# A change to a kernel

A Trainium2 kernel in raw Bass. Each change is traced through the code before it is run; then its result is given, and at the end why.

## The inputs

From the reference program:

~~~python
D_MODEL = 1024
BATCH = 1
SEQ = 256
DEPTH = 2
N_MIXERS = 2
N_MAMBA = (DEPTH + 1) // 2
N_MOBA = DEPTH // 2
SSM_EXPAND = 2
SSM_D_INNER = SSM_EXPAND * D_MODEL
SSM_HEAD_DIM = 64
SSM_HEADS = SSM_D_INNER // SSM_HEAD_DIM
SSM_GROUPS = 8
SSM_HEADS_PER_GROUP = SSM_HEADS // SSM_GROUPS
SSM_STATE = 128
SSM_CONV = 4
SSM_CHUNK = 256
SSM_CONV_DIM = SSM_D_INNER + 2 * SSM_GROUPS * SSM_STATE
SSM_IN_DIM = SSM_D_INNER + SSM_CONV_DIM + SSM_HEADS
ATTN_HEAD_DIM = 64
ATTN_HEADS = D_MODEL // ATTN_HEAD_DIM
MOBA_BLOCK = 256
MOBA_TOPK = 3
MOBA_Q_CHUNK = 16
ALIBI_MAX_BIAS = 8.0
D_FF = 2816
RMS_EPS = 1e-6
N_CONV_LAYERS = (DEPTH + N_MIXERS - 1) // N_MIXERS
N_NSA_LAYERS = DEPTH // N_MIXERS
CONV_WIDTH = 31
N_HEADS = 16
HEAD_DIM = 64
N_KV = 4
GROUP = N_HEADS // N_KV
ROT_DIM = HEAD_DIM // 4
ROPE_THETA = 500000.0
CMP_LEN = 32
CMP_STRIDE = 16
CMP_HIDDEN = 256
SEL_LEN = 64
SEL_TOPK = 16
WINDOW = 512
Q_BLOCK = 128
FFN_CONV_WIDTH = 3
EPS = 1e-6
PROJ_COLS = sum(PROJ_SIZES)
def setup_inputs(seed=0):
    out = dict(first_inputs(seed))
    for name, value in second_inputs(seed + 1).items():
        if name != "x":
            out[name + "_2"] = value
    return out
def setup_inputs(seed=0):
    import zlib
    import numpy as np
    out = dict(_drawn_inputs(seed))
    spreads = {}
    factors = {'ssm_conv_b': 6.036,
     'ssm_d': 4.882,
     'ssm_norm_w': 2.967,
     'conv_b_pw1_2': 3.838,
     'conv_ln_b_2': 4.021,
     'nsa_q_norm_2': 8.0,
     'nsa_kc_norm_2': 8.0,
     'nsa_ks_norm_2': 8.0,
     'nsa_kw_norm_2': 8.0,
     'nsa_pe_k_2': 8.0,
     'ffn_b_dw_2': 4.318}
    for name, (base, spread) in spreads.items():
        noise = np.random.default_rng([zlib.crc32(name.encode()), seed]).standard_normal(out[name].shape)
        drawn = base * np.exp(spread * noise) if base else spread * noise
        out[name] = __import__('jax').numpy.asarray(drawn.astype(out[name].dtype))
    for name, factor in factors.items():
        out[name] = (out[name] * factor).astype(out[name].dtype)
    return out
~~~

## The kernel

This version passes the check below. Parts that the changes do not touch are left out, as marked.

~~~python
from contextlib import ExitStack
import numpy as np
import concourse.bass as bass
from concourse import mybir
F32 = mybir.dt.float32
BF16 = mybir.dt.bfloat16
F32R = mybir.dt.float32r
ALU = mybir.AluOpType
ACT = mybir.ActivationFunctionType
AX_X = mybir.AxisListType.X
P = 128
L = 256
D = 1024
KD = D // P
# ... lines 15 to 17 left out
INNER = 2048
# ... lines 19 to 25 left out
NCMP = 15
# ... lines 27 to 36 left out
AT_SLOT = {}
SLOTS = 0
for _name, _n in LAYERS:
    AT_SLOT[_name] = SLOTS
# ... lines 41 to 52 left out
NSMALL = KD * SH + KD * 48 + 4 * HD
# ... lines 54 to 84 left out
        for half in (0, 8):
# ... lines 86 to 103 left out
def build(nc, x_in, vec_in, small_in, con_in, mod_in, w_in, out):
    with ExitStack() as ctx:
        def sb(name, shape, dt=F32):
            return ctx.enter_context(nc.sbuf_tensor(name, shape, dt))
        def sem(name):
            return ctx.enter_context(nc.semaphore(name))
# ... lines 110 to 114 left out
        small = sb("small", [P, NSMALL])
# ... lines 116 to 119 left out
        X = sb("X", [P, KD, L])
        h_at = nc.sbuf_base
        H = sb("H", [P, KD, L])
        rstd = sb("rstd", [P, 2 * L])
        rtok = sb("rtok", [P, 2])
        modv = sb("modv", [P, 24])
        modsc = sb("modsc", [P, KD])
# ... lines 127 to 146 left out
        H_hi = rounded("H_hi", 10 * L, KD, L)
        H_lo = nc.alloc_sbuf_tensor_at("H_lo", [P, KD, L], F32R, offset=h_at)
# ... lines 149 to 193 left out
        stat = ctx.enter_context(nc.psum_tensor("stat", [P, 512], F32))
# ... lines 195 to 197 left out
        def v1(name, col=0, n=1):
            return vec[:, VEC[name] + col:VEC[name] + col + n]
# ... lines 200 to 202 left out
        vec_landed, con_landed, small_landed, x_landed = (sem(s) for s in (
            "vec_landed", "con_landed", "small_landed", "x_landed"))
# ... lines 205 to 209 left out
        modvec_ready = sem("modvec_ready")
# ... lines 211 to 219 left out
        xn_ready = sem("xn_ready")
        h_ready = sem("h_ready")
# ... lines 222 to 228 left out
        raw_ready = sem("raw_ready")
# ... lines 230 to 258 left out
        NSA_HEADS = [(j // 4 * 2 + half) * 4 + j % 4 for j in range(KD) for half in (0, 1)]
# ... lines 260 to 271 left out
        def _(sp):
            sp.dma_start(vec[:, :], vec_in).then_inc(vec_landed, 16)
            def load_mod(n, m, wait):
                if wait is not None:
                    sp.wait_ge(mod_used, wait)
                sp.dma_start(mring[:, n % MRING, :, :], mod_in[m]).then_inc(mod_landed[n % MRING], 16)
            for n in range(MRING):
                load_mod(n, n, None)
            sp.dma_start(X[:, :, :], x_in).then_inc(x_landed, 16)
            sp.dma_start(con[:, :], con_in).then_inc(con_landed, 16)
            sp.dma_start(small[:, :], small_in).then_inc(small_landed, 16)
            for n in range(MRING, MSLOTS):
                load_mod(n, n, n - MRING + 1)
            for j in range(RING):
                sp.dma_start(ring[:, j, :], w_in[j]).then_inc(slot_landed[j], 16)
            MIX = (NMOD - 1) * MSLOTS // MRING
            with sp.Fori(1, MIX + 1) as it:
                for j in range(RING):
                    sp.wait_ge(slot_done, (it - 1) * RING + j + 1)
                    sp.dma_start(ring[:, j, :], w_in[it * RING + j]).then_inc(slot_landed[j], 16)
                for j in range(MRING):
                    load_mod(j, it * MRING + (MSLOTS - MRING) + j, it * MRING + (MSLOTS - 2 * MRING) + j + 1)
            with sp.Fori(MIX + 1, SLOTS // RING) as it:
                for j in range(RING):
                    sp.wait_ge(slot_done, (it - 1) * RING + j + 1)
                    sp.dma_start(ring[:, j, :], w_in[it * RING + j]).then_inc(slot_landed[j], 16)
            sp.wait_ge(x_ready, XR["end"])
            sp.dma_start(out, X[:, :, :]).then_inc(out_stored, 16)
            sp.wait_ge(out_stored, 16)
        @block.gpsimd
        def _(pool):
# ... lines 303 to 305 left out
            def fold(m, it):
                n0 = m * MSLOTS
                for i in range(MSLOTS):
# ... lines 309 to 311 left out
                    for e in range(2):
                        k = 2 * kp + e
                        w = mring[:, i % MRING, e, :]
                        if k == 0:
                            order.link(pool.tensor_tensor(dst, w, cact[:, k:k + 1].to_broadcast([P, D]), ALU.mult))
                        else:
                            order.link(pool.tensor_tensor(modprod[:, :], w, cact[:, k:k + 1].to_broadcast([P, D]), ALU.mult))
                            ins = pool.tensor_tensor(dst, dst, modprod[:, :], ALU.add)
# ... lines 320 to 332 left out
        def _(pe):
            state = dict(h=0, free=0, sq=0, mod=0, misc=0, split=0, hid=0, rcp=0)
# ... lines 335 to 338 left out
            def reduce_mod():
                m = state["mod"]
                pe.wait_ge(mod_used, MSLOTS * (m + 1))
                for j in range(24):
                    ins = mm(misc[:, j:j + 1], modacc[:, m % 2, j * P:(j + 1) * P], ones[:, 0:1],
                             start=True, stop=True, skip_group_check=True)
                ins.then_inc(mod_reduced, 1)
                state["mod"] += 1
            def sum_tiles(src, n):
                for m in range(n):
                    state["sq"] += 1
                    pe.wait_ge(sq_ready, state["sq"])
                    for tt in range(2):
                        ins = mm(stat[:, tt:tt + 1], src[:, m, tt * P:(tt + 1) * P], ones[:, 0:1],
                                 start=(m == 0 and tt == 0), stop=(m == n - 1), skip_group_check=True)
                ins.then_inc(stat_ready, 1)
                state["rcp"] += 1
                pe.wait_ge(rcp_ready, state["rcp"])
                for tt in range(2):
# ... lines 358 to 366 stand in the diff
                for k in range(KD):
                    if first:
                        state["h"] += 1
                        pe.wait_ge(h_ready, state["h"])
                    for e in range(2):
                        ins = mm(bank[:, e * L:(e + 1) * L], w[:, k * L + e * P:k * L + (e + 1) * P], src[:, k, :],
                                 start=(k == 0 and e == 0), stop=(k == KD - 1), skip_group_check=True)
                ins.then_inc(slot_done, 1)
            def three(dst, w, cols, x_hi, x_lo, start, stop):
                hi, lo = w_hi[w][:, cols], w_lo[w][:, cols]
# ... lines 377 to 383 stand in the diff
                def gate_up(s, it=0):
                    f = hidden_tile(s)
                    pe.wait_ge(split_ready, s0 + s + 1 + it * 6)
                    if f >= 2:
                        pe.wait_ge(pair_free, f0 + f - 1 + it * 4)
                    for k in range(KD):
                        if s == 0:
                            state["h"] += 1
                            pe.wait_ge(h_ready, state["h"])
                        for e in range(2):
                            ins = three(up[:, f % 2, e * L:(e + 1) * L], s % 3,
                                        slice(k * L + e * P, k * L + (e + 1) * P), H_hi[:, k, :], H_lo[:, k, :],
                                        start=(k == 0 and e == 0), stop=(k == KD - 1))
                    ins.then_inc(slot_done, 1)
                def down(s, p, it=0, last=False):
                    pe.wait_ge(split_ready, s0 + s + 1 + it * 6)
                    pe.wait_ge(hid_ready, f0h + 2 * p + 2 + it * 4)
                    for m in range(KD):
                        for e in range(2):
                            h = (2 * p + e) % 4
                            ins = three(acc_t(m), s % 3, slice((e * KD + m) * P, (e * KD + m + 1) * P),
                                        hid_hi[:, h, :], hid_lo[:, h, :], start=False, stop=False)
                        if last and m % 2 and m < KD - 1:
                            ins.then_inc(down_ready, 1)
                    ins.then_inc(slot_done, 1)
                f0h = state["hid"]
                gate_up(0)
                gate_up(1)
                with pe.Fori(0, ROUNDS) as it:
                    for s in (2, 5):
# ... lines 414 to 419 stand in the diff
                state["split"] += FSLOTS
            def project_out(n0, src):
                for j in range(4):
                    w = landed(n0 + j)
                    for k in range(KD):
                        if j == 0:
                            state["h"] += 1
                            pe.wait_ge(h_ready, state["h"])
# ... lines 428 to 437 left out
            def ssm(n0):
                pe.wait_ge(small_landed, 16)
                wdt = small[:, 0:KD * SH].rearrange("p (k n) -> p k n", k=KD)
                for k in range(KD):
                    state["h"] += 1
                    pe.wait_ge(h_ready, state["h"])
                    ins = mm(misc[0:SH, 0:L], wdt[:, k, :], H[:, k, :], start=(k == 0), stop=(k == KD - 1),
# ... lines 445 to 447 left out
                pair(n0, up[:, 0, :], H)
                pair(n0 + 1, up[:, 1, :], H)
                for n in range(2, RING):
                    pe.wait_ge(pair_free, f0 + n - 1)
                    pair(n0 + n, up[:, n % 2, :], H)
                with pe.Fori(0, 3) as it:
                    for n in range(RING, 2 * RING):
                        pe.wait_ge(pair_free, f0 + n - 1 + it * RING)
                        pair(n0 + n, up[:, n % 2, :], H, it)
# ... lines 457 to 507 left out
                    mm(bc[:, P:L], dta_hi[:, 1, h:h + 1].to_broadcast([P, P]), tri_r[:, L:TRI], start=False,
                       stop=False, skip_group_check=True)
                    mm(bc[:, P:L], dta_lo[:, 1, h:h + 1].to_broadcast([P, P]), tri_r[:, L:TRI], start=False,
                       stop=True, skip_group_check=True).then_inc(bc_ready, 1)
                    if h >= 2:
                        y(h - 2)
# ... lines 514 to 519 stand in the diff
                        if m == 0:
                            state["h"] += 1
                            pe.wait_ge(h_ready, state["h"])
                        ins = mm(acc_t(m), w[:, k * P:(k + 1) * P], Z[:, k, :], start=(k == 0 and m % 2 == 0),
                                 stop=(k == KI - 1), skip_group_check=True)
                    ins.then_inc(slot_done, 1)
            def value_pairs(n0, count):
                for j in range(count):
                    pe.wait_ge(pair_free, state["free"] - 1)
                    w = landed(n0 + j)
                    for k in range(KD):
                        for tt in range(2):
                            ins = mm(up[:, state["free"] % 2, tt * L:(tt + 1) * L], H[:, k, tt * P:(tt + 1) * P],
# ... lines 533 to 536 left out
            def pairs(n0, count):
                for j in range(count):
                    if j >= 2:
                        pe.wait_ge(pair_free, state["free"] - 1)
                    pair(n0 + j, up[:, state["free"] % 2, :], H, first=(j == 0))
                    state["free"] += 1
            def attention(units, base):
                units = list(units)
                n = len(units)
                for u in range(n + 3):
# ... lines 547 to 564 left out
                    if u >= 3:
# ... lines 566 to 568 left out
                        if a["first"] and a["base"] == 0 and a["tile"] >= 2:
                            pe.wait_ge(h_ready, state["h"] + a["tile"] - 1)
                        dst = up[a["base"]:a["base"] + HD, a["tile"] % 2, 0:L]
                        v = a["vcol"]
                        if a["cmp"] is not None and a["first"]:
# ... lines 574 to 576 left out
                        mm(dst, V[:, 0, v:v + HD], PT[:, t % 2, 0:L], start=(a["first"] and a["cmp"] is None),
                           stop=False, skip_group_check=True)
                        mm(dst[:, P:L], V[:, 1, v:v + HD], PT[:, t % 2, L:TRI], start=False, stop=a["last"],
                           skip_group_check=True).then_inc(o_done, 1)
            def moba(n0):
                pairs(n0, 8)
# ... lines 583 to 588 stand in the diff
                sum_tiles_plain(CV)
                sum_tiles(H, KD)
                project_out(n0 + 8, CV)
            def sum_tiles_plain(src):
                for m in range(KD):
                    state["h"] += 1
                    pe.wait_ge(h_ready, state["h"])
                    ins = mm(stat[:, 0:L], ones[:, :], src[:, m, :], start=(m == 0), stop=(m == KD - 1),
# ... lines 597 to 603 left out
            def nsa(n0):
# ... lines 605 to 613 left out
                pe.wait_ge(con_landed, 16)
                wgl = small[:, SMALL["w_gl"]:SMALL["w_gl"] + KD * 48].rearrange("p (k n) -> p k n", k=KD)
                misc_wait()
                for k in range(KD):
                    state["h"] += 1
                    pe.wait_ge(h_ready, state["h"])
                    for tt in range(2):
                        ins = mm(misc[:, tt * 48:(tt + 1) * 48], H[:, k, tt * P:(tt + 1) * P], wgl[:, k, :],
                                 start=(k == 0 and tt == 0), stop=(k == KD - 1), skip_group_check=True)
                misc_step(ins)
                for j in range(8):
                    if j >= 2:
                        pe.wait_ge(pair_free, state["free"] - 1)
                    pair(n0 + j, up[:, state["free"] % 2, :], H)
# ... lines 628 to 631 left out
                for c, (src, second) in enumerate(((KC, "ck2"), (VC, "cv2"))):
# ... lines 633 to 638 left out
                    for m in range(2):
                        w = landed(n0 + 10 + 2 * c + m)
                        for k in range(16):
                            ins = mm(stat[:, 60 * m:60 * m + 60], w[:, k * P:(k + 1) * P], zk[:, k, :],
                                     start=(k == 0 and m == 0), stop=(k == 15), skip_group_check=True)
                        ins.then_inc(slot_done, 1)
                    w2 = small[:, SMALL[second]:SMALL[second] + 2 * HD].rearrange("p (k n) -> p k n", k=2)
                    state["h"] += 1
                    pe.wait_ge(h_ready, state["h"])
# ... lines 648 to 675 left out
                        ins = pe.transpose(up[:, g // 2, ((g % 2) * 2 + tt) * P:((g % 2) * 2 + tt + 1) * P],
                                           pc[:, tt, g * P:(g + 1) * P], ident)
                misc_step(ins)
                misc_wait()
                attention(units_nsa(), UNITS["nsa"])
# ... lines 681 to 708 stand in the diff
            state = dict(x=0, h=0, xn=0, stat=0, free=0, hid=0, silu=0, dwc=0, misc=0, aux_v=0, mod=0)
            order = Chain(act, s_done)
            def root(width):
                state["stat"] += 1
                act.wait_ge(stat_ready, state["stat"])
                act.activation(rtok[:, :], stat[:, 0:2], ACT.Sqrt, scale=1.0 / width,
                               bias=eps[:, 0:1]).then_inc(root_ready, 1)
            def norm(scale, shift=None, mod=False, dest=H, own=False, first=False, parts=False):
                for m in range(KD):
                    if own:
                        act.wait_ge(h_ready, state["h"] - KD + m + 1)
                    elif first:
                        act.wait_ge(x_landed, 16)
                    else:
                        state["x"] += 1
                        act.wait_ge(x_ready, state["x"])
                    act.activation(H[:, m, :], X[:, m, :], ACT.Square).then_inc(sq_ready, 1)
                root(D)
                if mod:
                    state["mod"] += 1
                    act.wait_ge(modvec_ready, state["mod"])
                for m in range(KD):
# ... lines 731 to 740 stand in the diff
                    ins.then_inc(raw_ready if parts else h_ready, 1)
                    state["h"] += 1
            def mod_norm(first=False, parts=False):
                norm(lambda m: modsc[:, m:m + 1], lambda m: modv[:, m:m + 1], mod=True, first=first, parts=parts)
            def high(n0, s, it=0):
# ... lines 746 to 749 left out
                act.activation(w_hi[s % 3][:, :], ring[:, n % RING, :], ACT.Copy).then_inc(hi_ready, 1)
            def ffn(n0, conv=False):
                high(n0, 2)
                def after(s, it):
                    f = hidden_tile(s)
                    if f is not None:
                        a = act_buf[:, f % 2, :]
                        if conv:
                            act.wait_ge(dwc_ready, state["dwc"] + f + 1 + it * 4)
                            act.activation(a, a, ACT.Silu).then_inc(silu_ready, 1)
                        else:
                            act.wait_ge(slot_done, n0 + s + 1 + it * 6)
                            if f >= 2:
                                act.wait_ge(hid_ready, state["hid"] + f - 1 + it * 4)
                            act.activation(a, up[:, f % 2, 0:L], ACT.Silu).then_inc(silu_ready, 1)
                    if s + 3 + 6 * (it if isinstance(it, int) else 0) < FSLOTS:
                        high(n0, s + 3, it)
                    if f is not None:
                        act.wait_ge(pair_free, state["free"] + f + 1 + it * 4)
                        if f >= 2:
                            act.wait_ge(slot_done, n0 + 3 * (f // 2) - 1 + it * 6)
                        act.activation(hid_hi[:, f % 4, :], a, ACT.Copy).then_inc(hid_hi_ready, 1)
                for s in range(2):
                    after(s, 0)
                with act.Fori(0, ROUNDS - 1) as it:
                    for s in range(2, 8):
                        after(s, it)
                for s in range(2, 8):
                    after(s, ROUNDS - 1)
                state["free"] += NF
                state["hid"] += NF
                if conv:
                    state["dwc"] += NF
# ... lines 783 to 785 left out
            def ssm(n0):
                aux_wait()
                act.activation(dts[0:SH, 1, :], dts[0:SH, 1, :], ACT.Exp).then_inc(aux_s, 1)
                act.activation(negA, v1("a_log")[0:SH, :], ACT.Exp).then_inc(aux_s, 1)
                act.wait_ge(aux_s, 2)
                act.activation(dtx[0:SH, 0, :], dts[0:SH, 1, :], ACT.Ln, bias=ones[0:SH, 0:1]).then_inc(aux_s, 1)
                f0 = state["free"]
                with act.Fori(0, 8) as it:
                    for j in range(2):
                        act.wait_ge(pair_free, f0 + 1 + j + it * 2)
                        v = XBC[:, bass.ds(it * 4 + 2 * j, 2), :]
                        act.activation(v, v, ACT.Silu).then_inc(silu_ready, 1)
                with act.Fori(0, 4) as it:
                    for j in range(2):
                        act.wait_ge(slot_done, n0 + 17 + j + it * 2)
                        act.activation(Z[:, bass.ds(it * 4 + 2 * j, 2), :], up[:, j, :].rearrange("p (a t) -> p a t", a=2),
                                       ACT.Silu).then_inc(pair_free, 1)
                state["free"] += 24 + 8
                state["silu"] += 16
                act.wait_ge(misc_used, 1)
                act.activation(tri_r[:, :], cs("tri", 0, TRI), ACT.Copy).then_inc(aux_s, 1)
                def square(m):
                    act.wait_ge(y_free, 0 + m + 1)
                    act.activation(XBC[:, m, :], Z[:, m, :], ACT.Square).then_inc(sq_ready, 1)
                for h in range(SH):
                    act.wait_ge(seg_ready, h + 1)
                    act.activation(Wd[:, h % 4, :], Wd[:, h % 4, :], ACT.Exp).then_inc(exp_ready, 1)
                    if h >= 6 and h % 2 == 0:
                        square((h - 6) // 2)
                for m in range(SH // 2 - 3, SH // 2):
                    square(m)
                root(INNER)
            def attention(units, base):
                units = list(units)
                n = len(units)
                for u in range(n + 2):
# ... lines 822 to 828 left out
                    if u >= 2:
# ... lines 830 to 833 left out
                        act.activation(PT[:, t % 2, :], acc[:, 2 + t % 2, 0:TRI], ACT.Copy).then_inc(pt_ready, 1)
            def evacuate(n, dst, scale=1.0):
                act.wait_ge(slot_done, n + 1)
                act.activation(dst, up[:, state["free"] % 2, :].rearrange("p (a t) -> p a t", a=2), ACT.Copy,
                               scale=scale).then_inc(pair_free, 1)
                state["free"] += 1
            def moba(n0):
                for j in range(4):
                    evacuate(n0 + j, Q[:, 2 * j:2 * j + 2, :], HD ** -0.5)
                for j in range(4):
                    evacuate(n0 + 4 + j, K[:, 2 * j:2 * j + 2, :])
                for j in range(4):
                    evacuate(n0 + 8 + j, V[:, :, j * L:(j + 1) * L])
                attention(units_moba(), UNITS["moba"])
                state["h"] += KD
            def conformer(n0):
                for m in range(KD):
                    act.wait_ge(slot_done, n0 + m + 1)
                    if m >= 2:
                        act.wait_ge(pair_free, state["free"] - 1)
                    act.activation(sgb[:, m % 2, :], up[:, state["free"] % 2, L:2 * L], ACT.Sigmoid,
                                   bias=v1("b_pw1", KD + m)).then_inc(silu_ready, 1)
                    state["free"] += 1
                state["h"] += KD
                state["stat"] += 1
                for m in range(KD):
                    aux_wait()
                    act.activation(H[:, m, :], CV[:, m, :], ACT.Square).then_inc(sq_ready, 1)
                root(D)
                for m in range(KD):
                    state["xn"] += 1
                    act.wait_ge(xn_ready, state["xn"])
                    act.activation(CV[:, m, :], CV[:, m, :], ACT.Silu, scale=v1("ln_g", m),
                                   bias=v1("ln_b", m)).then_inc(h_ready, 1)
                    state["h"] += 1
            def head_root(n):
                state["misc"] += 1
                act.wait_ge(misc_ready, state["misc"])
                act.activation(rstd[:, 0:n], misc[:, 0:n], ACT.Sqrt, scale=1.0 / HD,
                               bias=eps[:, 0:1]).then_inc(root_ready, 1)
            def nsa(n0):
# ... lines 875 to 890 left out
                for c in range(2):
                    state["misc"] += 1
                    act.wait_ge(slot_done, n0 + 12 + 2 * c)
                    if c == 0:
                        act.activation(hidc.rearrange("p m n -> p (m n)"), stat[:, 0:120], ACT.Silu).then_inc(h_ready, 1)
# ... lines 896 to 899 left out
                    else:
                        act.activation(hidc.rearrange("p m n -> p (m n)"), stat[:, 0:120], ACT.Silu).then_inc(aux_s, 1)
# ... lines 902 to 907 left out
            act.activation(cact[:, :], v1("c", 0, KD), ACT.Silu).then_inc(cact_ready, 1)
            act.wait_ge(setup_done, 3)
            def gated_ffn(name, first=False):
                if not first:
                    high(AT_SLOT[name], 0)
                    high(AT_SLOT[name], 1)
                mod_norm(first=first, parts=True)
                if first:
                    high(AT_SLOT[name], 0)
                    high(AT_SLOT[name], 1)
                ffn(AT_SLOT[name])
            def plain_ffn(name, i):
                high(AT_SLOT[name], 0)
                high(AT_SLOT[name], 1)
                norm(lambda m: v1("ffn_g", i * KD + m), parts=True)
                ffn(AT_SLOT[name], conv=True)
            gated_ffn("ffn0", first=True)
            mod_norm()
            ssm(AT_SLOT["ssm"])
# ... lines 927 to 930 left out
            moba(AT_SLOT["moba"])
            gated_ffn("ffn3")
            norm(lambda m: v1("final_g", m), dest=X)
            norm(lambda m: v1("mix_g", m), own=True)
            conformer(AT_SLOT["conf"])
            plain_ffn("cffn0", 0)
            norm(lambda m: v1("mix_g", KD + m))
            nsa(AT_SLOT["nsa"])
            plain_ffn("cffn1", 1)
        @block.vector
        def _(dve):
            state = dict(root=0, free=0, silu=0, misc=0, mod=0, down=0, aux_s=3, split=0, hid=0, raw=0, rcp=0)
            order = Chain(dve, v_done)
            link = order.link
            def low(n0, s, it=0):
                n = n0 + s
                dve.wait_ge(hi_ready, state["split"] + s + 1 + it * 6)
                dve.tensor_tensor(w_lo[s % 3][:, :], ring[:, n % RING, :], w_hi[s % 3][:, :].bitcast(F32),
                                  ALU.subtract).then_inc(split_ready, 1)
            def inverse_root():
                state["root"] += 1
                dve.wait_ge(root_ready, state["root"])
# ... lines 953 to 959 stand in the diff
                    link(dve.tensor_tensor(modv[:, :], misc[:, 0:24], v1("mod_b", mod * 24, 24), ALU.add))
                    link(dve.tensor_scalar(gate[:, :], modv[:, 16:24], half, None, ALU.mult))
                    dve.scalar_tensor_tensor(out=modsc[:, :], in0=modv[:, 8:16], scalar=1.0,
# ... lines 963 to 976 stand in the diff
                                                   in1=X[:, m, :], op0=ALU.mult, op1=ALU.add)
                elif how == "bias":
                    ins = dve.scalar_tensor_tensor(out=X[:, m, :], in0=acc_t(m), scalar=v1("b_pw2", m),
                                                   in1=X[:, m, :], op0=ALU.add, op1=ALU.add)
                else:
                    ins = dve.tensor_tensor(X[:, m, :], acc_t(m), X[:, m, :], ALU.add)
                ins.then_inc(x_ready, 1)
            def update_ffn(n0, how, then=None):
                if then is not None:
                    low(then, 0)
                    low(then, 1)
                for m in range(KD):
# ... lines 989 to 991 left out
                    elif m == KD - 2:
# ... lines 993 to 1001 left out
            def ffn(n0, i=None, then=None):
                low(n0, 2)
                links = 0 if i is None else 8
                def after(s, it):
                    f = hidden_tile(s)
                    if f is not None:
                        o, a = act_buf[:, f % 2, :], up[:, f % 2, 0:L]
                        if i is not None:
                            def col(name, c):
                                if f < 2:
                                    return v1(name, c + f)
# ... lines 1013 to 1016 left out
                            w = [col("ffn_dw", (3 * i + j) * NF) for j in range(3)]
                            link(dve.tensor_scalar(o, a, w[2], col("ffn_db", i * NF), ALU.mult, ALU.add))
                            link(dve.scalar_tensor_tensor(out=o[:, 1:L], in0=a[:, 0:L - 1], scalar=w[1],
                                                          in1=o[:, 1:L], op0=ALU.mult, op1=ALU.add))
                            dve.scalar_tensor_tensor(out=o[:, 2:L], in0=a[:, 0:L - 2], scalar=w[0], in1=o[:, 2:L],
                                                     op0=ALU.mult, op1=ALU.add).then_inc(dwc_ready, 1)
                        dve.wait_ge(silu_ready, state["silu"] + f + 1 + it * 4)
                        dve.tensor_tensor(o, o, up[:, f % 2, L:2 * L], ALU.mult).then_inc(pair_free, 1)
                    if s + 3 + 6 * (it if isinstance(it, int) else 0) < FSLOTS:
                        low(n0, s + 3, it)
                    if f is not None:
                        dve.wait_ge(hid_hi_ready, state["hid"] + f + 1 + it * 4)
                        dve.tensor_tensor(hid_lo[:, f % 4, :], o, hid_hi[:, f % 4, :].bitcast(F32),
                                          ALU.subtract).then_inc(hid_ready, 1)
# ... lines 1031 to 1046 left out
                update_ffn(n0, "gate" if i is None else "plain", then)
# ... lines 1048 to 1050 left out
            def ssm(n0):
# ... lines 1052 to 1054 left out
                link(dve.tensor_scalar(v, misc[0:SH, 0:L], v1("dt_bias")[0:SH, :], None, ALU.add))
                dve.scalar_tensor_tensor(out=e, in0=v, scalar=-1.0, in1=v, op0=ALU.mult,
# ... lines 1057 to 1067 left out
                dve.tensor_scalar(e, dt, negA, None, ALU.mult).then_inc(misc_used, 1)
# ... lines 1069 to 1103 left out
                dve.tensor_tensor(dta_lo[:, :, :], dtT[:, 2:4, :], dta_hi[:, :, :].bitcast(F32),
                                  ALU.subtract).then_inc(dta_ready, 1)
                for j in range(8):
                    dve.wait_ge(xt_ready, j + 1)
                    dve.tensor_tensor(
# ... lines 1109 to 1111 left out
                        ALU.mult).then_inc(pair_free, 1)
                state["free"] += 8
                def weight(h):
# ... lines 1115 to 1117 left out
                    dve.tensor_tensor(Wd[:, h % 4, :], Wd[:, h % 4, :], acc[:, 2 + (h // HPG) % 2, 0:TRI],
                                      ALU.mult).then_inc(w_ready, 1)
                def gated(m):
# ... lines 1121 to 1123 left out
                    dve.tensor_tensor(Z[:, m, :], Z[:, m, :], Yt[:, m % 2, :], ALU.mult).then_inc(y_free, 1)
                for h in range(SH):
# ... lines 1126 to 1130 left out
                    dve.scalar_tensor_tensor(out=Wd[:, h % 4, L:TRI], in0=acc[:, h % 2, P:L],
                                             scalar=acT[:, 1, h:h + 1], in1=cs("mask_sq", L, TRI), op0=ALU.subtract,
                                             op1=ALU.add).then_inc(seg_ready, 1)
# ... lines 1134 to 1141 left out
                for m in range(KI):
                    dve.scalar_tensor_tensor(out=Z[:, m, :], in0=Z[:, m, :], scalar=v1("ssm_norm", m),
                                             in1=stat[:, L:2 * L], op0=ALU.mult, op1=ALU.mult).then_inc(h_ready, 1)
                update_slots(n0 + 24, 1, "gate")
            def attention(units, base):
# ... lines 1147 to 1157 left out
                def take(t):
                    a = units[t]
                    if a["last"] and a["base"] == HD:
                        dve.wait_ge(o_done, base["u"] + t + 1)
                        dve.tensor_copy(O[:, a["tile"], :], up[:, a["tile"] % 2, 0:L]).then_inc(h_ready, 1)
                for u in range(n + 4):
                    if u < n:
# ... lines 1165 to 1168 left out
                        if a["slope"] is not None:
                            dve.scalar_tensor_tensor(out=Pb[:, b, :], in0=cs("dist", 0, TRI), scalar=a["slope"],
                                                     in1=acc[:, u % 2, 0:TRI], op0=ALU.mult,
                                                     op1=ALU.add).then_inc(mask_done, 1)
                        else:
                            dve.tensor_tensor(Pb[:, b, :], acc[:, u % 2, 0:TRI], cs("mask_qk", 0, TRI),
                                              ALU.add).then_inc(mask_done, 1)
# ... lines 1176 to 1183 left out
            def moba(n0):
                state["free"] += 12
                attention(units_moba(), UNITS["moba"])
                update_slots(n0 + 12, 2, "gate")
            def conformer(n0):
                link(dve.memset(UP[:, :, 0:30], 0.0))
                for m in range(KD):
                    state["silu"] += 1
                    dve.wait_ge(silu_ready, state["silu"])
                    dve.scalar_tensor_tensor(out=UP[:, m, 30:30 + L], in0=up[:, state["free"] % 2, 0:L],
                                             scalar=v1("b_pw1", m), in1=sgb[:, m % 2, :], op0=ALU.add,
                                             op1=ALU.mult).then_inc(pair_free, 1)
                    state["free"] += 1
                    dve.wait_ge(pair_free, state["free"])
                    link(dve.tensor_scalar(CV[:, m, :], UP[:, m, 0:L], v1("w_dw", m), v1("b_dw", m), ALU.mult, ALU.add))
                    for tap in range(1, 31):
                        ins = dve.scalar_tensor_tensor(out=CV[:, m, :], in0=UP[:, m, tap:tap + L],
                                                       scalar=v1("w_dw", tap * KD + m), in1=CV[:, m, :], op0=ALU.mult,
                                                       op1=ALU.add)
                        if tap < 30:
                            link(ins)
                        else:
                            ins.then_inc(h_ready, 1)
                state["stat"] = UNITS["stat_at_conf"] + 1
                dve.wait_ge(stat_ready, state["stat"])
                link(dve.tensor_scalar(rstd[:, L:2 * L], stat[:, 0:L], 1.0 / D, None, ALU.mult))
                for m in range(KD):
                    dve.tensor_tensor(CV[:, m, :], CV[:, m, :], rstd[:, L:2 * L], ALU.subtract).then_inc(aux_v, 1)
                inverse_root()
                for m in range(KD):
                    dve.tensor_tensor(CV[:, m, :], CV[:, m, :], stat[:, L:2 * L], ALU.mult).then_inc(xn_ready, 1)
                update_slots(n0 + 8, 2, "bias")
# ... lines 1216 to 1221 left out
            def nsa(n0):
# ... lines 1223 to 1228 left out
                for j in range(6):
# ... lines 1230 to 1239 left out
                    dve.tensor_tensor(dst, dst, rot, ALU.add).then_inc(misc_used, 1)
                state["free"] += 10
                for c, (pe_name, src) in enumerate((("pe_k", KC), ("pe_v", VC))):
# ... lines 1243 to 1260 left out
                    else:
# ... lines 1262 to 1269 left out
                        ins.then_inc(h_ready, 1)
# ... lines 1271 to 1276 left out
                for tt in range(2):
                    add = cs("cmp_add", tt * 32, tt * 32 + NCMP).unsqueeze(1).unsqueeze(1).to_broadcast([P, 2, 4, NCMP])
                    for half in range(2):
                        link(dve.tensor_tensor(
                            p3[:, tt].rearrange("p (a b r) n -> p a b r n", a=2, b=2)[:, :, half, :, 0:NCMP],
                            acc[:, 2 * tt + half, 0:L].rearrange("p (a r n) -> p a r n", a=2, n=32)[:, :, :, 0:NCMP],
                            add, ALU.add))
                    link(dve.tensor_reduce(st32[:, 0, tt * AH:(tt + 1) * AH], p3[:, tt, :, 0:NCMP], AX_X, ALU.max))
                    ins = dve.tensor_tensor(
                        p3[:, tt, :, 0:NCMP], p3[:, tt, :, 0:NCMP],
                        st32[:, 0, tt * AH:(tt + 1) * AH].unsqueeze(2).to_broadcast([P, AH, NCMP]), ALU.subtract)
# ... lines 1288 to 1292 left out
                for tt in range(2):
                    one = cs("cmp_one", tt * 32, tt * 32 + 32).unsqueeze(1).to_broadcast([P, AH, 32])
                    link(dve.tensor_tensor(p3[:, tt], p3[:, tt], one, ALU.mult))
                    link(dve.tensor_reduce(st32[:, 0, tt * AH:(tt + 1) * AH], p3[:, tt], AX_X, ALU.add))
# ... lines 1297 to 1299 left out
                link(dve.tensor_tensor(st32[:, 0, :].rearrange("p (a h) -> p a h", a=2),
                                       st32[:, 0, :].rearrange("p (a h) -> p a h", a=2), g3, ALU.mult))
                for tt in range(2):
                    ins = dve.tensor_tensor(
                        p3[:, tt], p3[:, tt],
                        st32[:, 0, tt * AH:(tt + 1) * AH].unsqueeze(2).to_broadcast([P, AH, 32]), ALU.mult)
# ... lines 1306 to 1316 left out
            for i in range(MSLOTS):
# ... lines 1318 to 1320 left out
                for e in range(2):
                    k = 2 * kp + e
                    w = mring[:, i % MRING, e, :]
                    if k == 0:
                        link(dve.tensor_scalar(dst, w, cact[:, k:k + 1], None, ALU.mult))
                        continue
                    ins = dve.scalar_tensor_tensor(out=dst, in0=w, scalar=cact[:, k:k + 1], in1=dst, op0=ALU.mult,
                                                   op1=ALU.add)
# ... lines 1329 to 1334 left out
            dve.wait_ge(con_landed, 16)
            norm(0, 0.5, parts=True)
            low(0, 0)
            low(0, 1)
            ffn(AT_SLOT["ffn0"])
            norm(1)
            ssm(AT_SLOT["ssm"])
            norm(2, 0.5, parts=True)
            ffn(AT_SLOT["ffn1"], then=AT_SLOT["ffn2"])
            norm(3, 0.5, parts=True)
            ffn(AT_SLOT["ffn2"])
            norm(4)
            moba(AT_SLOT["moba"])
            norm(5, 0.5, parts=True)
            ffn(AT_SLOT["ffn3"])
# ... lines 1350 to 1360 stand in the diff
    "moba": dict(u=0),
    "nsa": dict(u=AH),
    "misc_at_nsa": 3,
    "stat_at_conf": 9,
}
def kernel(x, c, norm_g, mod_w, mod_b, ffn_w_gate, ffn_w_up, ffn_w_down, ssm_w_in, ssm_conv_w, ssm_conv_b,
# ... lines 1367 to 1385 left out
    vecs = dict(c=cols(c), norm_g=cols(norm_g), mod_b=cols(mod_b), conv_w=cols(A(ssm_conv_w)[0, :, 0]),
                conv_b=cols(ssm_conv_b), dt_bias=pad(ssm_dt_bias), a_log=pad(ssm_a_log),
                ssm_d=cols(np.repeat(A(ssm_d)[0], HD)[None]), ssm_norm=cols(ssm_norm_w),
                final_g=cols(A(final_norm_g)[None]), mix_g=cols(mix_norm_g_2), ffn_g=cols(ffn_norm_g_2),
# ... lines 1390 to 1401 left out
    small = np.concatenate([w_in[:, :, INNER + 4096:].reshape(P, -1), nsa_in[:, :, at[7]:].reshape(P, -1),
# ... lines 1403 to 1421 left out
    heads = [(j // 4 * 2 + half) * 4 + j % 4 for j in range(KD) for half in (0, 1)]
    q_cols = np.concatenate([np.arange(h * HD, (h + 1) * HD) for h in heads])
    pw1 = ktiles(conv_w_pw1_2[0])
    stream = {
        "ffn0": swiglu(0, 0),
        "ssm": wide(w_in[:, :, INNER:INNER + 4096]) + wide(w_in[:, :, :INNER]) + wide(ktiles(ssm_w_out[0]), P),
        "ffn1": swiglu(0, 1),
        "ffn2": swiglu(1, 0),
        "moba": wide(ktiles(attn_w_qkv[0])) + wide(ktiles(attn_w_out[0])),
        "ffn3": swiglu(1, 1),
        "conf": both(pw1[:, :, :D], pw1[:, :, D:]) + wide(ktiles(conv_w_pw2_2[0])),
# ... lines 1433 to 1450 left out
~~~

## The check

Each version is built for the chip and then run in the instruction-level simulator with its race detector on. The run must end, and the outputs must be finite and agree with the reference within bounds. A version can fail by a data race, a semaphore race, a deadlock, NaN or inf, wrong values, a read of memory that it has not written, or a refusal by the build. The simulator fills memory that was never written with NaN and refuses most reads of bytes that still belong to an earlier tile.

## Change 1, to the kernel above

~~~diff
--- before.py
+++ after.py
@@ -358,9 +358,7 @@
                     ins = mm(stat[:, L + tt * P:L + (tt + 1) * P], rtok[:, tt:tt + 1].to_broadcast([P, P]), ident,
                              start=(tt == 0), stop=True, skip_group_check=True)
                 ins.then_inc(spread_ready, 1)
-            def norm(mod):
-                if mod:
-                    reduce_mod()
+            def norm():
                 sum_tiles(H, KD)
             def pair(n, bank, src, it=0, first=False, inc=True):
                 w = landed(n, it)
@@ -377,7 +375,7 @@
                 mm(dst, hi, x_hi, start=start, stop=False, skip_group_check=True)
                 mm(dst, hi, x_lo, start=False, stop=False, skip_group_check=True)
                 return mm(dst, lo, x_hi, start=False, stop=stop, skip_group_check=True)
-            def ffn():
+            def ffn(mod_next=False):
                 f0, s0 = state["free"], state["split"]
                 for b in range(4):
                     mm(acc[:, b, :], zeros[:, 0:P], zeros[:, :], start=True, stop=True, skip_group_check=True)
@@ -414,6 +412,8 @@
                         gate_up(s, it)
                         gate_up(s + 1, it)
                         down(s + 2, (s - 2) // 3, it)
+                if mod_next:
+                    reduce_mod()
                 down(FSLOTS - 1, PAIRS - 1, last=True)
                 state["free"] += NF
                 state["hid"] += NF
@@ -514,6 +514,7 @@
                 y(SH - 2)
                 y(SH - 1)
                 sum_tiles(XBC, KI)
+                reduce_mod()
                 for m in range(KD):
                     w = landed(n0 + 24 + m)
                     for k in range(KI):
@@ -583,6 +584,7 @@
                 value_pairs(n0 + 8, 4)
                 pe.wait_ge(pair_free, state["free"])
                 attention(units_moba(), UNITS["moba"])
+                reduce_mod()
                 project_out(n0 + 12, O)
             def conformer(n0):
                 pairs(n0, 8)
@@ -681,28 +683,28 @@
                 project_out(n0 + 14, O)
             pe.wait_ge(setup_done, 3)
             pe.wait_ge(con_landed, 16)
-            norm(True)
+            norm()
+            reduce_mod()
+            ffn(mod_next=True)
+            norm()
+            ssm(AT_SLOT["ssm"])
+            norm()
+            ffn(mod_next=True)
+            norm()
+            ffn(mod_next=True)
+            norm()
+            moba(AT_SLOT["moba"])
+            norm()
             ffn()
-            norm(True)
-            pe.wait_ge(con_landed, 16)
-            ssm(AT_SLOT["ssm"])
-            norm(True)
+            norm()
+            state["h"] += KD
+            norm()
+            conformer(AT_SLOT["conf"])
+            norm()
             ffn()
-            norm(True)
-            ffn()
-            norm(True)
-            moba(AT_SLOT["moba"])
-            norm(True)
-            ffn()
-            norm(False)
-            state["h"] += KD
-            norm(False)
-            conformer(AT_SLOT["conf"])
-            norm(False)
-            ffn()
-            norm(False)
+            norm()
             nsa(AT_SLOT["nsa"])
-            norm(False)
+            norm()
             ffn()
         @block.scalar
         def _(act):
@@ -731,10 +733,10 @@
                     state["xn"] += 1
                     act.wait_ge(xn_ready, state["xn"])
                     if parts and shift is None:
-                        act.activation(H_hi[:, m, :], H[:, m, :], ACT.Copy, scale=scale(m))
+                        ins = act.activation(H_hi[:, m, :], H[:, m, :], ACT.Copy)
                     elif parts:
-                        act.activation(H_hi[:, m, :], H[:, m, :], ACT.Identity, scale=scale(m), bias=shift(m))
-                    if shift is None:
+                        ins = act.activation(H_hi[:, m, :], H[:, m, :], ACT.Identity, bias=shift(m))
+                    elif shift is None:
                         ins = act.activation(dest[:, m, :], H[:, m, :], ACT.Copy, scale=scale(m))
                     else:
                         ins = act.activation(dest[:, m, :], H[:, m, :], ACT.Identity, scale=scale(m), bias=shift(m))
@@ -953,7 +955,7 @@
                 dve.reciprocal(rtok[:, :], rtok[:, :]).then_inc(rcp_ready, 1)
                 state["rcp"] += 1
                 dve.wait_ge(spread_ready, state["rcp"])
-            def norm(mod=None, half=1.0, parts=False):
+            def norm(mod=None, half=1.0, parts=False, gain=None, col=0):
                 if mod is not None:
                     state["mod"] += 1
                     dve.wait_ge(mod_reduced, state["mod"])
@@ -963,14 +965,27 @@
                                              in1=v1("norm_g", mod * KD, KD), op0=ALU.add,
                                              op1=ALU.mult).then_inc(modvec_ready, 1)
                 inverse_root()
+                if not parts:
+                    for m in range(KD):
+                        dve.tensor_tensor(H[:, m, :], X[:, m, :], stat[:, L:2 * L], ALU.mult).then_inc(xn_ready, 1)
+                    return
+                def scaled(m):
+                    sc = v1(gain, col + m) if gain else modsc[:, m:m + 1]
+                    dve.scalar_tensor_tensor(out=H[:, m, :], in0=X[:, m, :], scalar=sc, in1=stat[:, L:2 * L],
+                                             op0=ALU.mult, op1=ALU.mult).then_inc(xn_ready, 1)
+                scaled(0)
+                scaled(1)
                 for m in range(KD):
-                    dve.tensor_tensor(H[:, m, :], X[:, m, :], stat[:, L:2 * L], ALU.mult).then_inc(xn_ready, 1)
-                if parts:
-                    for m in range(KD):
-                        state["raw"] += 1
-                        dve.wait_ge(raw_ready, state["raw"])
-                        dve.tensor_tensor(H_lo[:, m, :], H[:, m, :], H_hi[:, m, :].bitcast(F32),
-                                          ALU.subtract).then_inc(h_ready, 1)
+                    state["raw"] += 1
+                    dve.wait_ge(raw_ready, state["raw"])
+                    if gain:
+                        ins = dve.tensor_tensor(H_lo[:, m, :], H[:, m, :], H_hi[:, m, :].bitcast(F32), ALU.subtract)
+                    else:
+                        ins = dve.scalar_tensor_tensor(out=H_lo[:, m, :], in0=H[:, m, :], scalar=modv[:, m:m + 1],
+                                                       in1=H_hi[:, m, :].bitcast(F32), op0=ALU.add, op1=ALU.subtract)
+                    ins.then_inc(h_ready, 1)
+                    if m + 2 < KD:
+                        scaled(m + 2)
             def update(m, how):
                 if how == "gate":
                     ins = dve.scalar_tensor_tensor(out=X[:, m, :], in0=acc_t(m), scalar=gate[:, m:m + 1],
@@ -1350,11 +1365,11 @@
             norm()
             norm()
             conformer(AT_SLOT["conf"])
-            norm(parts=True)
+            norm(parts=True, gain="ffn_g")
             ffn(AT_SLOT["cffn0"], i=0)
             norm()
             nsa(AT_SLOT["nsa"])
-            norm(parts=True)
+            norm(parts=True, gain="ffn_g", col=KD)
             ffn(AT_SLOT["cffn1"], i=1)
 XR = {"end": 10 * KD}
 UNITS = {
~~~

### Trace

1. The diff, hunk by hunk.
   - PE `norm` loses its `mod` argument and its leading `reduce_mod()`; only `sum_tiles(H, KD)` remains. Touches `misc[:, 0:24]`, `mod_used`, `mod_reduced`, `stat`, `rcp_ready`.
   - PE `ffn` gains `mod_next`, which calls `reduce_mod()` before the last `down`.
   - PE `ssm` calls `reduce_mod()` after `sum_tiles(XBC, KI)`.
   - PE `moba` calls it before `project_out`.
   - The PE main sequence is rewritten: `norm()`, `reduce_mod()`, `ffn(mod_next=True)`, and so on; a second `con_landed` wait goes.
   - ACT `norm`: with `parts`, only `H_hi` is written, without scale; the in-place write of `H` goes.
   - DVE `norm`: new `gain`, `col`; with `parts`, `H[m]` carries the scale and `H_lo` takes the shift from `modv`.
   - DVE calls pass `gain="ffn_g"`, and `col=KD` for the second.

2. Counts of `reduce_mod`. After the change: one at top level, one in ffn0, one in ssm, one each in ffn1 and ffn2, one in moba. That is 6. The printed DVE calls use mod 0 (ffn0), 1 (ssm), 2 (ffn1), 3 (ffn2), 4 (moba) and 5 (ffn3), also 6. The totals agree, and each reduce other than the first precedes its norm.

3. Can the earlier reduces starve on `mod_used`? PE needs `MSLOTS * (m + 1)`. The values of `MSLOTS`, `MRING` and `RING` are left out. `pair` runs 6 + 3 x 6 = 24 times in ssm if `RING` is 6, and three chunks of D by four k pairs give `MSLOTS` 12. The old order needed mod 5 by slot 147, and SP's iteration `it` needs `slot_done` of 6 x `it`; `MRING` 2 would need 180, so it is at least 3. With 3, mod 1 needs 24 slots and ffn0 has finished 32 at the reduce; mod 2 needs 48 against 57; mod 5 needs 120 against 143. These close, as far as the constants inferred go; Pool's remaining waits are left out.

4. The first norm, PE side. The order is now `norm()` then `reduce_mod()`. `sum_tiles(H, KD)` runs m = 0..7, each with `pe.wait_ge(sq_ready, state["sq"])` for 1..8. ACT supplies these: `mod_norm(first=True, parts=True)` waits `x_landed` and increments `sq_ready` eight times, with no mod wait before them. After m = 7, `ins.then_inc(stat_ready, 1)`. Then `state["rcp"]` becomes 1 and PE executes `pe.wait_ge(rcp_ready, state["rcp"])`, that is rcp_ready >= 1. PE's queue cannot pass that wait.

5. Who increments `rcp_ready`? The printed line is in DVE's `inverse_root`: `dve.reciprocal(rtok[:, :], rtok[:, :]).then_inc(rcp_ready, 1)`. It follows `dve.wait_ge(root_ready, state["root"])`. ACT's `root(D)` waits `stat_ready` 1 and increments `root_ready`, and so far nothing blocks it. The question is whether DVE has reached `inverse_root`.

6. DVE side. After `dve.wait_ge(con_landed, 16)` comes `norm(0, 0.5, parts=True)`. `mod` is 0, which is not None, so `state["mod"]` becomes 1 and DVE executes `dve.wait_ge(mod_reduced, state["mod"])`, that is mod_reduced >= 1. The writes of `modv`, `gate` and `modsc` follow, and only then `inverse_root()`. The diff leaves this order alone: the call stands as context after the `modvec_ready` increment.

7. Who increments `mod_reduced`? `ins.then_inc(mod_reduced, 1)` in PE's `reduce_mod`, the only printed place. Its first call is now after the `norm()` of step 4. So:
   - PE waits for rcp_ready >= 1, which DVE gives only after mod_reduced >= 1.
   - DVE waits for mod_reduced >= 1, which PE gives only after rcp_ready >= 1.
   Before the change `norm(True)` called `reduce_mod()` ahead of `sum_tiles`, so PE gave `mod_reduced` first and the cycle did not exist. Each engine has its own instruction stream, and engines meet only through semaphores, as the Trainium skill states in its architecture overview. No other engine can break the cycle.

8. Could some other increment free it? `rcp_ready` starts the count at 1 on PE (`rcp=0` in its state) and DVE's count also starts at 0, with this norm the first use. The earlier DVE block folds the modulation weights through `link` and has no root. ACT stands at `act.wait_ge(modvec_ready, 1)` after `root(D)`, and `modvec_ready` comes from DVE behind the same wait. SP stops once the ring is full, at `slot_done` 1, since PE has consumed nothing. Pool has no printed increment of either semaphore. The cycle stands on every schedule.

9. Later norms. In ffn0 `reduce_mod()` runs before `down(FSLOTS - 1, ...)`, so at DVE's `norm(1)` mod_reduced would already be 2. The same holds in ssm, ffn1, ffn2 and moba. Only the first norm is out of order.

10. The new DVE read of `modsc`. DVE writes it with `then_inc(modvec_ready, 1)` and does not wait on that before `scaled(0)`. Between them are the reciprocal and `dve.wait_ge(spread_ready, ...)`, which follows PE's `rcp_ready` wait. The Trainium skill's VectorE page warns that DRAIN does not make a same-engine read after write safe, and adds that one intervening DVE op or a semaphore removes the stale read. Here there is an intervening op plus a semaphore round trip through PE. No fault is established.

11. `H_lo` lies at `h_at`, over `H`. `scaled(m)` writes `H[m]`, ACT waits `xn_ready` and writes `H_hi[m]`, `raw_ready` releases DVE, which rewrites `H[m]` elementwise in place as `H_lo[m]`. The first two `scaled` run ahead and `scaled(m + 2)` touches another tile, so trips m = 0, 3 and 7 all order: 8 `xn_ready`, 8 `raw_ready`, 8 `h_ready`. With m = 6 and 7 no `scaled` follows.

12. Values: H x scale + shift, minus its rounding, equals the former residual. For `gain`, `v1("ffn_g", col + m)` with `col` 0 or KD matches ACT's `i * KD + m`. The `elif` chain gives one `ins` per trip. These close.

13. `modv` is overwritten at the next `norm(mod)`. ACT's bias reads finish before `raw_ready` or `h_ready`, which DVE or PE has waited on by then. `misc[:, 0:24]` is read before `modvec_ready`, on which the later `h_ready` chain rests. What else uses `misc` late in ssm is left out.

14. Weighing. The certain fault, met before any ffn, is the cycle between PE's `rcp_ready` wait and DVE's `mod_reduced` wait in the first norm. Nothing else found competes with it. The forecast is a deadlock at the first norm.

Verdict before the run: it deadlocks (chance of passing: 3 in 100).

### Result

The version deadlocked.

~~~text
DeadlockException: Deadlock detected!
simulate(): machine quiescent with 55 timeline(s) still parked — deadlock:
  core 0 I-11870: parked on SemWait { wait: SyncWait { sync_type: semaphore, id: 113, ant_name: Some("slot_done"), wait_mode: sem_ge_reg, wait_value: None, wait_reg: Some("SP_tmp_105") }, receive_overhead_ns: 0 }
  core 0 I-276: parked on SemWait { wait: SyncWait { sync_type: semaphore, id: 110, ant_name: Some("mod_landed0"), wait_mode: sem_ge_imm, wait_value: Some(80), wait_reg: None }, receive_overhead_ns: 35 }
  core 0 I-6613: parked on SemWait { wait: SyncWait { sync_type: semaphore, id: 116, ant_name: Some("modvec_ready"), wait_mode: sem_ge_imm, wait_value: Some(1), wait_reg: None }, receive_overhead_ns: 4 }
  core 0 I-827: parked on SemWait { wait: SyncWait { sync_type: semaphore, id: 123, ant_name: Some("rcp_ready"), wait_mode: sem_ge_imm, wait_value: Some(1), wait_reg: None }, receive_overhead_ns: 29 }
[cut]
~~~

## Trying a fix

Step 7 found it. I-827 is parked on `rcp_ready` >= 1 and I-6613 on `modvec_ready` >= 1; both increments lie behind DVE's unsatisfied `mod_reduced` wait. Only the first `reduce_mod()` is placed after its norm; it must precede it.

~~~diff
--- before.py
+++ after.py
@@ -684,6 +684,6 @@
             pe.wait_ge(setup_done, 3)
             pe.wait_ge(con_landed, 16)
+            reduce_mod()
             norm()
-            reduce_mod()
             ffn(mod_next=True)
             norm()
~~~

PE now gives `mod_reduced` 1 before it waits for `rcp_ready`, as the passing kernel did, and the six reduces still match six modulated norms. The five hoisted reduces stay. The remaining risks are the new DVE read of `modsc`, ordered only through the later reciprocal and PE's answer, and left-out uses of `misc` near the reduces in ssm and moba. Both look sound, so a pass is likely. Chance of passing: 84 in 100.

The patched version passed the check.

The run confirms that PE's order in the first norm was the fault, though only in the simulator, as the patched version was not run on a chip. The patch cures it. It gives up one part of the change: the first `reduce_mod()` again stands ahead of PE's sums, while the five hoisted ones stay. DVE's own parked line is not among the lines printed; its wait is read from the code. The sentence before the patch that the reduce must precede its norm is too strict, as DVE's `norm` is another place to mend: `inverse_root()` could precede the `mod_reduced` wait for mod 0. The write of `modsc` would then stand directly before the read in `scaled(0)` and would need a wait between them.

## Why change 1 failed

A call that waits for another engine may not stand ahead of the increment that the other engine needs first. `sum_tiles` looks like pure PE work, but it contains a wait for DVE's reciprocal, and DVE's `norm` puts its modulation wait ahead of `inverse_root()`. The old `norm(mod)` protected both by calling `reduce_mod()` before the sums.

A chip would hang too: engines meet only through semaphores, as the Trainium skill states. That is not run.

The trace in hindsight. The forecast was right, by the real cause. Steps 4 to 7 decided it, and they hold.

Recounted: 33 slots per ffn and 32 for ssm give 32 before ffn0's last `down`, 57 in ssm and 143 in moba, against needs of 24, 48 and 120. `MSLOTS` 12 and `MRING` 3 were inferred from left-out lines; the `mod_landed0` wait at 80, five loads of 16, fits the fifth use of that slot. Step 13 left the `misc` uses open; the run of the patched version met no fault there, in the simulator. Step 10's read of `modsc` ran too, with no wait added before it, and the check raised nothing.

To carry over. When a producer call is moved past another call on one engine, check every semaphore wait inside the call it now follows: does the engine that must satisfy that wait first wait, directly or through another engine, for the moved producer? Check the first use separately, since the later ones here had their reduce issued ahead.
